# A change to a kernel

A Trainium2 kernel in Tile. Each change is traced through the code before it is run; then its result is given, and at the end why.

## The inputs

From the reference program:

~~~python
D_MODEL = 1024
BATCH = 1
SEQ = 512
DEPTH = 1
M_HEADS = 4
M_HEAD_DIM = 256
M_WIDTH = M_HEADS * M_HEAD_DIM
M_CHUNK = 64
CONV_WIDTH = 4
N_HEADS = 8
N_KV_GROUPS = 2
N_HPG = N_HEADS // N_KV_GROUPS
N_HEAD_DIM = 64
N_WIDTH = N_HEADS * N_HEAD_DIM
N_KV_WIDTH = N_KV_GROUPS * N_HEAD_DIM
CMP_BLOCK = 32
CMP_STRIDE = 16
CMP_HIDDEN = 128
SEL_BLOCK = 64
SEL_TOPK = 16
WINDOW = 512
Q_BLOCK = 128
ROPE_THETA = 500000.0
ROPE_DIM = N_HEAD_DIM // 4
NORM_EPS = 1e-6
NEG = -1e30
FORCE = 1e9
IN_SPLITS = (
    ("m_q", M_WIDTH), ("m_k", M_WIDTH), ("m_v", M_WIDTH), ("m_o", M_WIDTH), ("m_z", M_WIDTH),
    ("m_i", M_HEADS), ("m_f", M_HEADS),
    ("n_q", N_WIDTH), ("n_kc", N_KV_WIDTH), ("n_vc", N_KV_WIDTH),
    ("n_ks", N_KV_WIDTH), ("n_vs", N_KV_WIDTH), ("n_kw", N_KV_WIDTH), ("n_vw", N_KV_WIDTH),
    ("n_g", 3 * N_HEADS), ("n_z", N_WIDTH),
    ("g_a", D_MODEL), ("g_b", D_MODEL),
)
IN_WIDTH = sum(w for _, w in IN_SPLITS)
~~~

The reference program's inputs, by name, type and shape:

~~~text
x: float32 [1, 512, 1024]
positions: int32 [1, 512]
norm_g: float32 [1, 1024]
w_in: float32 [1, 1024, 8992]
conv_q_w: float32 [1, 4, 1024]
conv_q_b: float32 [1, 1024]
conv_k_w: float32 [1, 4, 1024]
conv_k_b: float32 [1, 1024]
b_igate: float32 [1, 4]
b_fgate: float32 [1, 4]
mh_norm_g: float32 [1, 1024]
cmp_pos_k: float32 [1, 32, 64]
cmp_w1_k: float32 [1, 2048, 128]
cmp_w2_k: float32 [1, 128, 64]
cmp_pos_v: float32 [1, 32, 64]
cmp_w1_v: float32 [1, 2048, 128]
cmp_w2_v: float32 [1, 128, 64]
b_nsa_gate: float32 [1, 24]
w_branch_a: float32 [1, 1024, 1024]
w_branch_b: float32 [1, 512, 1024]
w_out: float32 [1, 1024, 1024]
final_norm_g: float32 [1024]
~~~

## The kernel

This version passes the check below.

~~~python
from collections import deque
import numpy as np
import concourse.bacc as _bacc
import concourse.bass as bass
import concourse.tile as tile
from concourse import mybir
from concourse._compat import with_exitstack
from concourse.bass_utils import run_bass_kernel_spmd
F32 = mybir.dt.float32
F32R = mybir.dt.float32r
I32 = mybir.dt.int32
AF = mybir.ActivationFunctionType
OP = mybir.AluOpType
AX = mybir.AxisListType.X
T = 512
D = 1024
NT = T // 128
ND = D // 128
EPS = 1e-6
BIG = 1e30
NEGINF = -3.0e38
FILL = 4
LAG = 2
NORM_FILL = 30
MQ, MK, MV, MO, MZ, MI = 0, 1024, 2048, 3072, 4096, 5120
NQ, NKC, NVC, NKS, NVS, NKW, NVW = 5128, 5640, 5768, 5896, 6024, 6152, 6280
NG, NZ, GA, GB = 6408, 6432, 6944, 7968
NCMP = 31
CI, CTRI, CROT, CCAUS, CDM, CCM, CC01, CINV, CEND = np.cumsum(
    [0, 128, 128, 128, 512, 128, 128, 128, 8]
).tolist()
def _constants():
    c = np.zeros((128, CEND), np.float32)
    p = np.arange(128)
    c[:, CI : CI + 128] = np.eye(128)
    c[:, CTRI : CTRI + 128] = p[:, None] <= p[None, :]
    for base in (0, 64):
        for i in range(8):
            c[base + i + 8, CROT + base + i] = -1.0
            c[base + i, CROT + base + i + 8] = 1.0
    c[:, CCAUS + 384 : CCAUS + 512] = np.where(p[None, :] > p[:, None], -BIG, 0.0)
    c[:, CDM : CDM + 128] = np.where(p[:, None] > p[None, :], BIG, 0.0)
    for qb in range(NT):
        n = np.arange(32)
        ok = (16 * n[None, :] + 31 <= 128 * qb + p[:, None]) & (n[None, :] < NCMP)
        c[:, CCM + qb * 32 : CCM + qb * 32 + 32] = np.where(ok, 0.0, -BIG)
        c[:, CC01 + qb * 32 : CC01 + qb * 32 + 32] = ok
    inv = np.power(np.float32(500000.0), -np.arange(8, dtype=np.float32) * np.float32(0.125))
    c[:, CINV : CINV + 8] = inv[None, :].astype(np.float32)
    return c
@with_exitstack
def build(
    ctx, tc, x, positions, norm_g, w_in, conv_q_w, conv_q_b, conv_k_w, conv_k_b, b_igate,
    b_fgate, mh_norm_g, cmp_pos_k, cmp_w1_k, cmp_w2_k, cmp_pos_v, cmp_w1_v, cmp_w2_v,
    b_nsa_gate, w_branch_a, w_branch_b, w_out, final_norm_g, consts, out,
):
    nc = tc.nc
    pe, act, dve, pool = nc.tensor, nc.scalar, nc.vector, nc.gpsimd
    A = act.activation
    pers = ctx.enter_context(tc.tile_pool(name="pers", bufs=1))
    wp = ctx.enter_context(tc.tile_pool(name="wp", bufs=2))
    psum = ctx.enter_context(tc.tile_pool(name="psum", bufs=2, space=bass.MemoryType.PSUM))
    def bank(tag, bufs):
        return psum.tile([128, 512], F32, name=tag, tag=tag, bufs=bufs)
    PP = lambda: bank("pp", 3)
    PS = lambda: bank("ps", 2)
    PT = lambda: bank("pt", 2)
    PO = lambda: bank("po", 1)
    def f(ap):
        return ap.bitcast(F32)
    cst = pers.tile([128, CEND], F32, name="cst")
    ident = cst[:, CI : CI + 128]
    hTh = pers.tile([128, ND, T], F32R, name="hTh")
    hTl = pers.tile([128, ND, T], F32R, name="hTl")
    mhalf = pers.tile([128, 4], F32, name="mhalf")
    pool.memset(mhalf, -0.5)
    def rsqrt(pl, v, n, tag):
        r = pl.tile([128, n], F32, name=tag + "r", tag=tag + "r")
        t = pl.tile([128, n], F32, name=tag + "t", tag=tag + "t")
        pool.tensor_tensor(r, v, mhalf[:, :n], OP.pow)
        dve.tensor_tensor(t, v, r, OP.mult)
        dve.tensor_tensor(t, t, r, OP.mult)
        dve.tensor_scalar(t, t, -0.5, 1.5, OP.mult, OP.add)
        dve.tensor_tensor(r, r, t, OP.mult)
        return r
    def split(src, hi, lo, eng="a"):
        if eng == "a":
            A(hi, src, AF.Copy)
        elif eng == "p":
            pool.tensor_scalar(hi, src, 1.0, 1.0, OP.mult, OP.mult)
        else:
            dve.tensor_copy(hi, src)
        dve.tensor_tensor(lo, src, f(hi), OP.subtract)
    wv = w_in[0].rearrange("(k p) c -> p k c", p=128)
    def weights(src, eng="a"):
        nk, n = src.shape[1], src.shape[2]
        raw = wp.tile([128, nk, n], F32, name="wr", tag="wr", bufs=4)
        nc.sync.dma_start(raw, src)
        hi = wp.tile([128, nk, n], F32R, name="wh", tag="wh", bufs=3)
        lo = wp.tile([128, nk, n], F32R, name="wl", tag="wl", bufs=3)
        split(raw, hi, lo, eng)
        return hi, lo
    def wcols(c0):
        return weights(wv[:, :, c0 : c0 + 128])
    def wwide(view, c0):
        ws = [weights(view[:, k : k + 4, c0 : c0 + 256]) for k in (0, 4)]
        return (lambda k: ws[k // 4][0][:, k % 4, :]), (lambda k: ws[k // 4][1][:, k % 4, :])
    def mm3(ps, lh, ll, rh, rl, ks, start=True, stop=True):
        n = len(ks)
        for i, k in enumerate(ks):
            a, b, c, d = lh(k), ll(k), rh(k), rl(k)
            pe.matmul(ps, a, c, start=start and i == 0, stop=False)
            pe.matmul(ps, a, d, start=False, stop=False)
            pe.matmul(ps, b, c, start=False, stop=stop and i == n - 1)
    class Stream:
        def __init__(self, ahead):
            self.ahead, self.jobs, self.ready, self.cur = ahead, deque(), deque(), None
        def add(self, load, gen):
            self.jobs.append((load, gen))
        def fetch(self):
            while self.jobs and len(self.ready) < self.ahead:
                load, gen = self.jobs.popleft()
                self.ready.append((load(), gen))
        def step(self, n):
            while n:
                if self.cur is None:
                    self.fetch()
                    if not self.ready:
                        return
                    w, gen = self.ready.popleft()
                    self.cur = gen(w)
                    self.fetch()
                n -= 1
                if next(self.cur, self) is self:
                    self.cur = None
        def run(self, jobs=1):
            for _ in range(jobs):
                self.step(1)
                while self.cur is not None:
                    self.step(1)
        def drain(self):
            while self.cur is not None or self.jobs or self.ready:
                self.step(1)
    def passes(ps, lh, ll, rh, rl, nk):
        for k in range(nk):
            a, b, c, d = lh(k), ll(k), rh(k), rl(k)
            pe.matmul(ps, a, c, start=k == 0, stop=False)
            yield
            pe.matmul(ps, a, d, start=False, stop=False)
            yield
            pe.matmul(ps, b, c, start=False, stop=k == nk - 1)
            if k < nk - 1:
                yield
    def cols(c0, post, parts=1):
        def gen(w):
            ps = PP()
            n = T // parts
            for i in range(parts):
                ts = slice(i * n, i * n + n)
                yield from passes(
                    ps[:, ts], lambda k: w[0][:, k, :], lambda k: w[1][:, k, :],
                    lambda k: hTh[:, k, ts], lambda k: hTl[:, k, ts], ND,
                )
                if i < parts - 1:
                    yield
            post(ps)
        stream.add(lambda: wcols(c0), gen)
    stream = Stream(2)
    prm = pers.tile([128, 8, 11], F32, name="prm")
    cpos = pers.tile([128, 32], F32, name="cpos")
    rotR = pers.tile([128, 128], F32R, name="rotR")
    gates = pers.tile([128, NT, 24], F32, name="gates")
    li = pers.tile([128, NT, 4], F32, name="li")
    lf = pers.tile([128, NT, 4], F32, name="lf")
    ghl = pers.tile([36, T], F32R, name="ghl")
    sel = pers.tile([36, 4], F32R, name="sel")
    Fc = pers.tile([128, NT, 4], F32, name="Fc")
    cs = pers.tile([128, NT, 4], F32, name="cs")
    em = pers.tile([128, NT, 4], F32, name="em")
    nsa = tc.tile_pool(name="nsa", bufs=1)
    np_ = nsa.__enter__()
    vsw = np_.tile([128, NT, 2, 2, 2, 64], F32R, name="vsw")
    Ct = np_.tile([128, T], F32, name="Ct")
    St = np_.tile([128, T], F32, name="St")
    rp = tc.tile_pool(name="rope", bufs=2)
    rpp = rp.__enter__()
    KC = [[np_.tile([128, 2, 32], F32R, name=f"KC{g}{i}") for i in range(2)] for g in range(2)]
    VC = [np_.tile([64, 2, 2, 64], F32R, name=f"VC{g}") for g in range(2)]
    with tc.tile_pool(name="ph0", bufs=2, side="right") as p0, tc.tile_pool(
        name="small", bufs=1, side="right"
    ) as sp:
        SW = 288
        xts = [p0.tile([128, D], F32, name="xt", tag="xt", bufs=4) for _ in range(NT)]
        raw = sp.tile([128, ND, SW], F32, name="sraw")
        grow = p0.tile([1, D], F32, name="grow", bufs=1)
        act.preload_act_table_set("natural_log_exp_and_others")
        for hs in (slice(0, 512), slice(512, D)):
            nc.sync.dma_start(xts[0][:, hs], x[0, 0:128, hs])
        nc.sync.dma_start(grow, norm_g)
        nc.sync.dma_start(cst[:, :CROT], consts[:, :CROT])
        for k in (0, 4):
            ks = slice(k, k + 4)
            nc.sync.dma_start(raw[:, ks, 0:128], wv[:, ks, NVS : NVS + 128])
            nc.sync.dma_start(raw[:, ks, 128:280], wv[:, ks, NVW : NVW + 152])
            nc.sync.dma_start(raw[:, ks, 280:288], wv[:, ks, MI : MI + 8])
        for tb in range(1, NT):
            nc.sync.dma_start(xts[tb], x[0, tb * 128 : (tb + 1) * 128, :])
        one = p0.tile([1, 128], F32, name="one", bufs=1)
        pool.memset(one, 1.0)
        gB = []
        for hf in range(2):
            ps = PS()
            pe.matmul(ps, one, grow[:, hf * 512 : hf * 512 + 512], start=True, stop=True)
            gB.append(ps)
        shi = sp.tile([128, ND, SW], F32R, name="shi")
        slo = sp.tile([128, ND, SW], F32R, name="slo")
        def small_split(k):
            ks = slice(k, k + 2)
            if k % 4:
                A(shi[:, ks], raw[:, ks], AF.Copy)
            else:
                pool.tensor_scalar(shi[:, ks], raw[:, ks], 1.0, 1.0, OP.mult, OP.mult)
            eng = pool if k % 4 else dve
            eng.tensor_tensor(slo[:, ks], raw[:, ks], f(shi[:, ks]), OP.subtract)
        epst = p0.tile([128, 1], F32, name="epst", bufs=1)
        pool.memset(epst, EPS)
        ssq = p0.tile([128, NT], F32, name="ssq", bufs=1)
        rs = []
        def stats(tb):
            sq = p0.tile([128, D], F32, name="sq", tag="sq", bufs=1)
            A(sq, xts[tb], AF.Square, accum_out=ssq[:, tb : tb + 1])
            v = p0.tile([128, 1], F32, name="v", tag="v", bufs=4)
            ln = p0.tile([128, 1], F32, name="ln", tag="ln", bufs=4)
            A(ln, ssq[:, tb : tb + 1], AF.Ln, bias=epst[:, 0:1], scale=1.0 / D)
            e = pool if tb else dve
            e.tensor_scalar(v, ssq[:, tb : tb + 1], 1.0 / D, EPS, OP.mult, OP.add)
            r = p0.tile([128, 1], F32, name="r", tag="r", bufs=4)
            A(r, ln, AF.Exp, scale=-0.5)
            e.tensor_tensor(v, r, v, OP.mult)
            e.tensor_tensor(v, r, v, OP.mult)
            e.tensor_scalar(v, v, -0.5, 1.5, OP.mult, OP.add)
            e.tensor_tensor(r, r, v, OP.mult)
            rs.append(r)
        stats(0)
        small_split(0)
        small_split(2)
        for tb in range(NT):
            xt, r = xts[tb], rs[tb]
            if tb + 1 < NT:
                stats(tb + 1)
            for hf in range(2):
                hs = slice(hf * 512, hf * 512 + 512)
                dve.scalar_tensor_tensor(xt[:, hs], xt[:, hs], r[:, 0:1], gB[hf], OP.mult, OP.mult)
                ps = PT()
                for k in range(4):
                    kk = hf * 4 + k
                    pe.transpose(ps[:, k * 128 : (k + 1) * 128], xt[:, kk * 128 : (kk + 1) * 128], ident)
                ks = slice(hf * 4, hf * 4 + 4)
                ts = slice(tb * 128, (tb + 1) * 128)
                split(
                    ps.rearrange("p (k t) -> p k t", k=4), hTh[:, ks, ts], hTl[:, ks, ts]
                )
                if tb == 0 and hf == 0:
                    small_split(4)
                    small_split(6)
        cols(NKC, lambda ps: blocks(0)(ps), 2)
        cols(NVC, lambda ps: blocks(1)(ps))
        cols(NKS, lambda ps: kpost(0)(ps))
        cols(NKW, lambda ps: kpost(1)(ps))
        stream.fetch()
        gp = sp.tile([128, NT, 32], F32, name="gp")
        bif = sp.tile([128, 8], F32, name="bif")
        bng = sp.tile([128, 24], F32, name="bng")
        nc.sync.dma_start(bif[:, 0:4], b_igate[0].partition_broadcast(128))
        nc.sync.dma_start(bif[:, 4:8], b_fgate[0].partition_broadcast(128))
        nc.sync.dma_start(bng, b_nsa_gate[0].partition_broadcast(128))
        for tb in range(NT):
            ps = PP()
            mm3(
                ps[:, :SW],
                lambda k: hTh[:, k, tb * 128 : (tb + 1) * 128],
                lambda k: hTl[:, k, tb * 128 : (tb + 1) * 128],
                lambda k: shi[:, k, :], lambda k: slo[:, k, :], range(ND),
            )
            pv = ps[:, 0:256].rearrange("p (b g d) -> p b g d", b=2, g=2)
            for b in range(2):
                split(pv[:, b], vsw[:, tb, b, :, 0, :], vsw[:, tb, b, :, 1, :])
            dve.tensor_tensor(gp[:, tb, 0:24], ps[:, 256:280], bng, OP.add)
            dve.tensor_tensor(gp[:, tb, 24:32], ps[:, 280:288], bif, OP.add)
        nc.sync.dma_start(cst[:, CROT:], consts[:, CROT:])
        rows = sp.tile([11, D], F32, name="rows")
        crow = sp.tile([32, 128], F32, name="crow")
        pi = sp.tile([4, 128], I32, name="pi")
        nc.sync.dma_start(pi, positions[0].rearrange("(a b) -> a b", a=4))
        nc.sync.dma_start(crow[0:16, :], cmp_pos_k[0].rearrange("(a b) d -> a (b d)", b=2))
        nc.sync.dma_start(crow[16:32, :], cmp_pos_v[0].rearrange("(a b) d -> a (b d)", b=2))
        r0 = 0
        for a in (conv_q_w, conv_q_b, conv_k_w, conv_k_b, mh_norm_g):
            src = a[0] if len(a.shape) == 3 else a
            nc.sync.dma_start(rows[r0 : r0 + src.shape[0], :], src)
            r0 += src.shape[0]
        pool.tensor_scalar(rotR, cst[:, CROT : CROT + 128], 1.0, 1.0, OP.mult, OP.mult)
        ps = PT()
        for k in range(8):
            pe.transpose(ps[:, k * 11 : (k + 1) * 11], rows[:, k * 128 : (k + 1) * 128], ident[:11, :11])
        pe.transpose(ps[:, 96:128], crow, ident[:32, :32])
        pf = sp.tile([4, 128], F32, name="pf")
        dve.tensor_copy(pf, pi)
        pe.transpose(ps[:, 128:132], pf, ident[:4, :4])
        dve.tensor_copy(prm, ps[:, 0:88].rearrange("p (k r) -> p k r", k=8))
        dve.tensor_scalar(prm[:, :, 10], prm[:, :, 10], 0.25, None, OP.mult)
        dve.tensor_copy(cpos, ps[:, 96:128])
        posT = sp.tile([128, NT], F32, name="posT")
        dve.tensor_copy(posT, ps[:, 128:132])
        ang = sp.tile([128, 2, NT, 8], F32, name="ang")
        kk = sp.tile([128, 2, NT, 8], F32, name="kk")
        sc = sp.tile([128, 2, NT, 8], F32, name="sc")
        inv = cst[:, CINV : CINV + 8]
        for i in range(2):
            dve.tensor_tensor(
                ang[:, i], posT.unsqueeze(2).broadcast_to([128, NT, 8]),
                inv.unsqueeze(1).broadcast_to([128, NT, 8]), OP.mult,
            )
            dve.tensor_scalar(kk[:, i], ang[:, i], 1.0 / (2 * np.pi), 0.25 * i, OP.mult, OP.add)
        MAGIC = 12582912.0
        dve.tensor_scalar(kk, kk, MAGIC, -MAGIC, OP.add, OP.add)
        tp = 2 * np.pi
        c1 = np.float32(6.28125)
        c2 = np.float32(np.round((tp - float(c1)) * 2**21) / 2**21)
        c3 = np.float32(tp - float(c1) - float(c2))
        for cc in (c1, c2, c3):
            dve.scalar_tensor_tensor(ang, kk, -float(cc), ang, OP.mult, OP.add)
        dve.tensor_scalar(ang[:, 1], ang[:, 1], float(np.float32(np.pi / 2)), None, OP.add)
        dve.tensor_scalar(ang, ang, 3.1415925, -3.1415925, OP.min, OP.max)
        A(sc, ang, AF.Sin)
        cpad = sp.tile([128, NT, 2, 64], F32, name="cpad")
        spad = sp.tile([128, NT, 2, 64], F32, name="spad")
        pool.memset(cpad, 1.0)
        pool.memset(spad, 0.0)
        for g in range(2):
            for o in (0, 8):
                dve.tensor_copy(cpad[:, :, g, o : o + 8], sc[:, 1])
                dve.tensor_copy(spad[:, :, g, o : o + 8], sc[:, 0])
        for src, dst in ((cpad, Ct), (spad, St)):
            ps = PT()
            for tb in range(NT):
                pe.transpose(
                    ps[:, tb * 128 : (tb + 1) * 128], src[:, tb].rearrange("p g d -> p (g d)"), ident
                )
            A(dst, ps, AF.Copy)
        A(gates, gp[:, :, 0:24], AF.Tanh, scale=0.5)
        dve.tensor_scalar(gates, gates, 0.5, 0.5, OP.mult, OP.add)
        dve.tensor_copy(li, gp[:, :, 24:28])
        fa = sp.tile([128, NT, 4], F32, name="fa")
        fe = sp.tile([128, NT, 4], F32, name="fe")
        fz = sp.tile([128, NT, 4], F32, name="fz")
        fq = sp.tile([128, NT, 4], F32, name="fq")
        A(fa, gp[:, :, 28:32], AF.Abs)
        A(fe, fa, AF.Exp, scale=-1.0)
        dve.tensor_scalar(fz, fe, 2.0, None, OP.add)
        dve.reciprocal(fz, fz)
        dve.tensor_tensor(fz, fe, fz, OP.mult)
        dve.tensor_tensor(fq, fz, fz, OP.mult)
        dve.tensor_scalar(fa, fq, 2.0 / 17, 2.0 / 15, OP.mult, OP.add)
        for n in (13, 11, 9, 7, 5, 3, 1):
            dve.tensor_tensor(fa, fa, fq, OP.mult)
            dve.tensor_scalar(fa, fa, 2.0 / n, None, OP.add)
        dve.tensor_tensor(fz, fa, fz, OP.mult)
        dve.scalar_tensor_tensor(lf, gp[:, :, 28:32], 0.0, fz, OP.min, OP.subtract)
    ybp = ctx.enter_context(tc.tile_pool(name="ybp", bufs=1, side="right"))
    ybh = ybp.tile([128, 4, T], F32R, name="ybh")
    ybl = ybp.tile([128, 4, T], F32R, name="ybl")
    gtp = tc.tile_pool(name="gtp", bufs=1, side="right")
    gate = gtp.__enter__().tile([128, ND, T], F32, name="gate")
    for t in KC[0] + KC[1] + VC:
        pool.memset(f(t), 0.0)
    def silu2(dst, ps, pl, tag, bufs=2):
        t = pl.tile([128, T], F32, name="sl", tag=tag, bufs=bufs)
        A(t, ps, AF.Tanh, scale=0.5)
        dve.scalar_tensor_tensor(dst, t, 1.0, ps, OP.add, OP.mult)
    def gate_o(ct):
        cols(MO + ct * 128, lambda ps: A(gate[:, ct], ps, AF.Tanh, scale=0.5))
    def gate_z(ct):
        def post(ps):
            z = rpp.tile([128, T], F32, name="z", tag="z", bufs=1)
            silu2(z, ps, rpp, "slt", 1)
            dve.scalar_tensor_tensor(gate[:, ct], gate[:, ct], 1.0, z, OP.add, OP.mult)
        cols(MZ + ct * 128, post)
    def rope_a(ps):
        h = rpp.tile([128, T], F32R, name="rh", tag="rh")
        l = rpp.tile([128, T], F32R, name="rl", tag="rl")
        split(ps, h, l)
        a = rpp.tile([128, T], F32, name="ra", tag="ra")
        dve.tensor_tensor(a, ps, Ct, OP.mult)
        return h, l, a
    def rope_b(h, l, a):
        pr = PP()
        pe.matmul(pr, rotR, h, start=True, stop=False)
        pe.matmul(pr, rotR, l, start=False, stop=True)
        b = rpp.tile([128, T], F32, name="rb", tag="rb", bufs=1)
        dve.tensor_tensor(b, pr, St, OP.mult)
        dve.tensor_tensor(a, a, b, OP.add)
        return a
    cmp_pool = tc.tile_pool(name="cmp", bufs=1, side="right")
    cp = cmp_pool.__enter__()
    Xs, W1, W2, roped = [], [], [], {}
    for i, (w1, w2) in enumerate(((cmp_w1_k, cmp_w2_k), (cmp_w1_v, cmp_w2_v))):
        W1.append(cp.tile([128, 16, 128], F32, name=f"w1t{i}"))
        W2.append(cp.tile([128, 2, 64], F32, name=f"w2t{i}"))
    def blocks(i):
        def post(ps):
            w1, w2 = ((cmp_w1_k, cmp_w2_k), (cmp_w1_v, cmp_w2_v))[i]
            nc.sync.dma_start(W1[i], w1[0].rearrange("(j q) h -> q j h", q=128))
            for g in range(2):
                nc.sync.dma_start(W2[i][:, g, :], w2[0])
            Z = cp.tile([128, 2, 256], F32, name=f"Z{i}")
            for g in range(2):
                for p in range(2):
                    src = ps[g * 64 : g * 64 + 64, :].rearrange("p (u b) -> p u b", b=2)[:, :, p]
                    dst = Z[p * 64 : p * 64 + 64, g, :]
                    if p == 0:
                        A(dst, src, AF.Copy)
                    else:
                        dve.tensor_copy(dst, src)
            X = cp.tile([128, 16, 2, 32], F32, name=f"X{i}")
            pool.memset(X[:, :, :, 31:32], 0.0)
            for g in range(2):
                zz = Z[:, g, :]
                zin = bass.AP(zz.tensor, zz.offset, [zz.ap[0], [1, 16], [8, 31]])
                dve.tensor_tensor(
                    X[:, :, g, 0:31], zin,
                    cpos[:, i * 16 : i * 16 + 16].unsqueeze(2).broadcast_to([128, 16, 31]), OP.add,
                )
            Xs.append(X)
        return post
    def hidden(i):
        ph = PS()
        for j in range(16):
            pe.matmul(
                ph[:, :64], W1[i][:, j, :], Xs[i][:, j].rearrange("p g n -> p (g n)"),
                start=j == 0, stop=j == 15,
            )
        u = cp.tile([128, 64], F32, name=f"u{i}")
        u2 = cp.tile([128, 64], F32, name=f"u2{i}")
        A(u, ph[:, :64], AF.Copy)
        dve.tensor_tensor(u2, u, u, OP.mult)
        dve.tensor_scalar(u2, u2, 0.044715, 1.0, OP.mult, OP.add)
        dve.tensor_tensor(u2, u2, u, OP.mult)
        A(u2, u2, AF.Tanh, scale=float(np.sqrt(2 / np.pi)))
        dve.tensor_scalar(u2, u2, 0.5, 0.5, OP.mult, OP.add)
        dve.tensor_tensor(u, u, u2, OP.mult)
        return u
    def compress_k(hd):
        pk = PS()
        pe.matmul(pk[:, 0:64], W2[0].rearrange("p g d -> p (g d)"), hd, start=True, stop=True)
        for g in range(2):
            for hh in range(2):
                s = slice(hh * 64, hh * 64 + 64)
                split(pk[s, g * 32 : g * 32 + 32], KC[g][0][s, hh, :], KC[g][1][s, hh, :], "d")
    def compress_v(hd):
        pk = PS()
        pe.matmul(pk[:64, 0:64], hd, W2[1][:, 0, :], start=True, stop=True)
        for g in range(2):
            for hh in range(2):
                s = slice(hh * 32, hh * 32 + 32)
                split(pk[g * 32 : g * 32 + 32, 0:64], VC[g][s, hh, 0, :], VC[g][s, hh, 1, :], "d")
    KK = {}
    def keys(b, k):
        for g in range(2):
            s = slice(g * 64, g * 64 + 64)
            o = slice((1 - g) * 64, (1 - g) * 64 + 64)
            kh = np_.tile([128, T], F32R, name=f"kh{b}{g}")
            kl = np_.tile([128, T], F32R, name=f"kl{b}{g}")
            A(kh[s, :], k[s, :], AF.Copy)
            dve.tensor_tensor(kl[s, :], k[s, :], f(kh[s, :]), OP.subtract)
            A(kh[o, :], k[s, :], AF.Copy)
            dve.tensor_copy(kl[o, :], f(kl[s, :]))
            KK[b, g] = kh, kl
    heads = {}
    def queries(c):
        def post(ps):
            roped["q", c] = rope_a(ps)
        cols(NQ + c * 128, post)
    def query_heads(c):
        H, L, a = roped.pop(("q", c))
        q = rope_b(H, L, a)
        Th = []
        for hh in range(2):
            s = slice(hh * 64, hh * 64 + 64)
            o = slice((1 - hh) * 64, (1 - hh) * 64 + 64)
            t = rpp.tile([128, T], F32R, name="Th", tag=f"Th{hh}")
            A(t[s, :], q[s, :], AF.Copy)
            dve.tensor_tensor(t[o, :], q[s, :], f(t[s, :]), OP.subtract)
            Th.append(t)
        heads[c] = H, L, Th
    def kpost(b):
        def post(ps):
            roped["k", b] = rope_a(ps)
        return post
    outs = {}
    def zpath(c):
        def post(ps):
            oc = outs.pop(c)
            nz = rpp.tile([128, T], F32, name="nz", tag="z", bufs=1)
            silu2(nz, ps, rpp, "slt", 1)
            dve.scalar_tensor_tensor(oc, oc, 0.5, nz, OP.mult, OP.mult)
            split(oc, ybh[:, c, :], ybl[:, c, :])
        cols(NZ + c * 128, post)
    queries(0)
    gl_ = [(fn, ct) for ct in range(ND) for fn in (gate_o, gate_z)]
    def some(n):
        for _ in range(n):
            if gl_:
                fn, ct = gl_.pop(0)
                fn(ct)
    some(2)
    queries(1)
    some(4)
    zpath(0)
    queries(2)
    some(3)
    zpath(1)
    queries(3)
    some(4)
    zpath(2)
    some(3)
    zpath(3)
    def mgate():
        pool.memset(f(ghl), 0.0)
        pool.memset(f(sel), 0.0)
        for o in (0, 32):
            dve.tensor_copy(sel[o : o + 4, :], ident[0:4, 0:4])
        ones = np_.tile([128, 128], F32, name="ones")
        pool.memset(ones, 1.0)
        lfs = np_.tile([128, NT, 4], F32, name="lfs")
        dve.memset(lfs[:, 0], 0.0)
        for tb in range(1, NT):
            dve.tensor_tensor(lfs[:, tb], lfs[:, tb - 1], lf[:, tb - 1], OP.add)
        yield
        pg = PP()
        fl = lambda t: t.rearrange("p b h -> p (b h)")
        pe.matmul(pg[:, 0:16], cst[:, CTRI : CTRI + 128], fl(lf), start=True, stop=False)
        pe.matmul(pg[:, 0:16], ones, fl(lfs), start=False, stop=True)
        dve.tensor_copy(Fc, pg[:, 0:16].rearrange("p (b h) -> p b h", b=NT))
        dve.tensor_tensor(cs, li, Fc, OP.subtract)
        yield
        pc = PP()
        for tb in range(NT):
            pe.transpose(pc[:4, tb * 128 : tb * 128 + 128], cs[:, tb], ident)
        gx = rpp.tile([4, T], F32, name="gx", tag="rb", bufs=1)
        cT = rpp.tile([4, T], F32, name="cT", tag="z", bufs=1)
        dve.tensor_copy(cT, pc[:4, :])
        dve.tensor_tensor_scan(gx, cT, cT, 0.0, OP.max, OP.max)
        split(gx, ghl[0:4, :], ghl[32:36, :], "d")
        yield
        yield
        pm = PP()
        for tb in range(NT):
            pe.transpose(pm[:, tb * 4 : tb * 4 + 4], gx[:, tb * 128 : tb * 128 + 128], ident[:4, :4])
        dve.tensor_tensor(em, pm[:, 0:16].rearrange("p (b h) -> p b h", b=NT), Fc, OP.add)
        A(em, em, AF.Exp, scale=-1.0)
    stream.run(3)
    u0 = hidden(0)
    stream.run()
    keys(0, rope_b(*roped.pop(("k", 0))))
    u1 = hidden(1)
    stream.run()
    keys(1, rope_b(*roped.pop(("k", 1))))
    stream.step(4)
    compress_k(u0)
    query_heads(0)
    stream.step(8)
    compress_v(u1)
    cmp_pool.__exit__(None, None, None)
    ap_ = tc.tile_pool(name="att", bufs=2)
    at = ap_.__enter__()
    causal = cst[:, CCAUS : CCAUS + 512]
    POFF = [0, 128, 384, 768]
    KOFF = [0, 512, 896, 1152]
    gv = gates.rearrange("p b (h r) -> p b h r", r=3)
    cm = cst[:, CCM : CCM + 128].rearrange("p (b n) -> p b n", b=NT)
    c01 = cst[:, CC01 : CC01 + 128].rearrange("p (b n) -> p b n", b=NT)
    comp = {}
    def compressed(c):
        g = c // 2
        H, L, _ = heads[c]
        psc = PP()
        kcv = [t.rearrange("p g n -> p (g n)") for t in KC[g]]
        for qb in range(NT):
            qs = slice(qb * 128, qb * 128 + 128)
            mm3(
                psc[:, qb * 64 : qb * 64 + 64], lambda k: H[:, qs], lambda k: L[:, qs],
                lambda k: kcv[0], lambda k: kcv[1], [0],
            )
        sc = at.tile([128, NT, 2, 32], F32, name="sc", tag="sc", bufs=1)
        mx = at.tile([128, NT, 2], F32, name="mx", tag="mx")
        pscv = psc[:, 0:256].rearrange("p (b g n) -> p b g n", b=NT, g=2)
        dve.tensor_tensor(sc, pscv, cm.unsqueeze(2).broadcast_to([128, NT, 2, 32]), OP.add)
        scf = sc.rearrange("p b g n -> p (b g) n")
        mxf = mx.rearrange("p b g -> p (b g)")
        dve.tensor_reduce(mxf, scf, AX, OP.max)
        dve.tensor_tensor(scf, scf, mxf.unsqueeze(2).broadcast_to([128, 8, 32]), OP.subtract)
        A(sc, sc, AF.Exp, scale=0.125)
        dve.tensor_reduce(mxf, scf, AX, OP.add)
        dve.reciprocal(mxf, mxf)
        dve.tensor_tensor(mx, mx, gv[:, :, 2 * c : 2 * c + 2, 0], OP.mult)
        dve.tensor_tensor(scf, scf, mxf.unsqueeze(2).broadcast_to([128, 8, 32]), OP.mult)
        dve.tensor_tensor(sc, sc, c01.unsqueeze(2).broadcast_to([128, NT, 2, 32]), OP.mult)
        yield
        yield
        yield
        ptc = PP()
        for qb in range(NT):
            pe.transpose(
                ptc[:64, qb * 128 : qb * 128 + 128], sc[:, qb].rearrange("p g n -> p (g n)"), ident
            )
        pch = at.tile([64, T], F32R, name="pch", tag="pch", bufs=2)
        pcl = at.tile([64, T], F32R, name="pcl", tag="pcl", bufs=2)
        split(ptc[:64, :], pch, pcl)
        comp[c] = pch, pcl
    def score(c, hh, b, qb, P, st):
        kh, kl = KK[b, c // 2]
        n = (qb + 1) * 128
        pss = PS()
        tq = heads[c][2][hh][:, qb * 128 : qb * 128 + 128]
        pe.matmul(pss[:, :n], tq, kh[:, :n], start=True, stop=False)
        pe.matmul(pss[:, :n], tq, kl[:, :n], start=False, stop=True)
        pv = P[:, POFF[qb] : POFF[qb] + n]
        dve.tensor_tensor_reduce(
            out=pv, in0=pss[:, :n], in1=causal[:, 512 - n : 512], scale=-0.125,
            scalar=-NEGINF, op0=OP.add, op1=OP.min, accum_out=st[:, 0, qb : qb + 1],
        )
        A(pv, pv, AF.Exp, bias=st[:, 0, qb : qb + 1], scale=-1.0, accum_out=st[:, 1, qb : qb + 1])
        if qb == NT - 1:
            dve.reciprocal(st[:, 2], st[:, 1])
            dve.tensor_tensor(st[:, 2], st[:, 2], gates[:, :, (2 * c + hh) * 3 + 1 + b], OP.mult)
            for j in range(NT):
                pj = P[:, POFF[j] : POFF[j] + (j + 1) * 128]
                pool.tensor_scalar(pj, pj, st[:, 2, j : j + 1], 1.0, OP.mult, OP.mult)
    def ptrans(P, kb):
        n = 512 - kb * 128
        pt = PT()
        for qb in range(kb, NT):
            pe.transpose(
                pt[:, (qb - kb) * 128 : (qb - kb) * 128 + 128],
                P[:, POFF[qb] + kb * 128 : POFF[qb] + kb * 128 + 128], ident,
            )
        th = at.tile([128, 512], F32R, name="pth", tag="pth", bufs=3)
        tl = at.tile([128, 512], F32R, name="ptl", tag="ptl", bufs=3)
        split(pt[:, :n], th[:, :n], tl[:, :n])
        return th, tl
    def pvmul(c, b, kb, po, th, tl):
        n = 512 - kb * 128
        vl = vsw[:, kb, b, c // 2].rearrange("p h d -> p (h d)")
        pe.matmul(po[:, kb * 128 :], vl, th[:, :n], start=False, stop=False)
        pe.matmul(po[:, kb * 128 :], vl, tl[:, :n], start=False, stop=b == 1 and kb == 3)
    def collect(c, hh, po):
        s = slice(hh * 64, hh * 64 + 64)
        if hh == 0:
            outs[c] = at.tile([128, T], F32, name="oc", tag="oc")
        oc = outs[c]
        A(oc[s, :], po[64:128, :], AF.Copy)
        dve.tensor_tensor(oc[s, :], po[0:64, :], oc[s, :], OP.add)
    units = [(c, hh, b) for c in range(4) for hh in range(2) for b in range(2)]
    side = []
    def tick(n=FILL):
        stream.step(n)
        for gen in list(side):
            if next(gen, side) is side:
                side.remove(gen)
    def new_p():
        return (
            at.tile([128, 1280], F32, name="P", tag="P", bufs=2),
            at.tile([128, 3, NT], F32, name="st", tag="st", bufs=4),
        )
    side.append(compressed(0))
    cur = new_p()
    for qb in range(NT):
        score(*units[0], qb, *cur)
        tick(4)
    late = deque()
    po = None
    for i, (c, hh, b) in enumerate(units):
        nxt = new_p() if i + 1 < 16 else None
        if i % 4 == 2 and c < 3:
            query_heads(c + 1)
            side.append(compressed(c + 1))
        if i == 1:
            side.append(mgate())
        for qb in range(NT):
            if nxt:
                score(*units[i + 1], qb, *nxt)
            tick()
            if late:
                late.popleft()()
        if b == 0:
            def first(c=c, hh=hh):
                vc = VC[c // 2][:, hh].rearrange("p i d -> p (i d)")
                pe.matmul(po, vc, comp[c][0], start=True, stop=False)
                pe.matmul(po, vc, comp[c][1], start=False, stop=False)
            while late:
                late.popleft()()
            po = PO()
            first()
        for kb in range(NT):
            tt = ptrans(cur[0], kb)
            tick()
            def apply(c=c, hh=hh, b=b, kb=kb, po=po, tt=tt):
                pvmul(c, b, kb, po, *tt)
                if b == 1 and kb == 3:
                    collect(c, hh, po)
            late.append(apply)
            if len(late) > LAG:
                late.popleft()()
        cur = nxt
    while late:
        late.popleft()()
        tick(2)
    while side:
        tick(2)
    stream.drain()
    ap_.__exit__(None, None, None)
    rp.__exit__(None, None, None)
    nsa.__exit__(None, None, None)
    yap = ctx.enter_context(tc.tile_pool(name="yap", bufs=1))
    yah = yap.tile([128, ND, T], F32R, name="yah")
    yal = yap.tile([128, ND, T], F32R, name="yal")
    sgp = ctx.enter_context(tc.tile_pool(name="sgp", bufs=4))
    halves = {}
    def gate_ab(base, j):
        def post(ps):
            s = sgp.tile([128, T], F32, name="s", tag="s")
            A(s, ps, AF.Tanh, scale=0.5)
            halves[base, j] = s
        cols(base + j * 128, post)
    mlp = tc.tile_pool(name="ml", bufs=1)
    mp = mlp.__enter__()
    idr = mp.tile([128, 128], F32R, name="idr")
    dmr = mp.tile([128, 128], F32R, name="dmr")
    dve.tensor_copy(idr, ident)
    dve.tensor_copy(dmr, cst[:, CDM : CDM + 128])
    qk, vv = {}, {}
    def conv(i, h, e):
        def post(ps):
            if e == 0:
                qk[i, h] = (
                    mp.tile([128, 2, T], F32R, name=f"qkh{i}", tag=f"qkh{i}"),
                    mp.tile([128, 2, T], F32R, name=f"qkl{i}", tag=f"qkl{i}"),
                )
            hi, lo = qk[i, h]
            ct = h * 2 + e
            w = lambda j: prm[:, ct, i * 5 + j : i * 5 + j + 1]
            u = mp.tile([128, T], F32, name="u", tag="u", bufs=2)
            A(u, ps, AF.Identity, bias=w(4), scale=w(3))
            for s in (1, 2, 3):
                dve.scalar_tensor_tensor(u[:, s:], ps[:, : T - s], w(3 - s), u[:, s:], OP.mult, OP.add)
            th = mp.tile([128, T], F32, name="th", tag="th", bufs=1)
            A(th, u, AF.Tanh, scale=0.5)
            dve.scalar_tensor_tensor(u, th, 1.0, u, OP.add, OP.mult)
            split(u, hi[:, e], lo[:, e])
        cols((MQ, MK)[i] + (h * 2 + e) * 128, post)
    def values(h):
        def gen(w):
            vh = mp.tile([128, NT, 258], F32R, name="vh", tag="vh")
            vl = mp.tile([128, NT, 256], F32R, name="vl", tag="vl")
            vv[h] = vh, vl
            pool.memset(f(vh[:, :, 256:257]), 1.0)
            pool.memset(f(vh[:, :, 257:258]), 0.0)
            for tb in range(NT):
                ts = slice(tb * 128, tb * 128 + 128)
                ps = PP()
                yield from passes(
                    ps[:, :256], lambda k: hTh[:, k, ts], lambda k: hTl[:, k, ts], *w, ND
                )
                split(ps[:, :256], vh[:, tb, 0:256], vl[:, tb])
                if tb < NT - 1:
                    yield
        stream.add(lambda: wwide(wv, MV + h * 256), gen)
    for h in range(4):
        for i in range(2):
            for e in range(2):
                conv(i, h, e)
        values(h)
    gate_ab(GA, 0)
    gate_ab(GB, 0)
    gate_ab(GA, 1)
    stream.run(5)
    for h in range(4):
        (qh, ql), (kh, kl) = qk[0, h], qk[1, h]
        vh, vl = vv[h]
        pgb = PS()
        sl = sel[:, h : h + 1].broadcast_to([36, 128])
        pe.matmul(pgb, sl, ghl, start=True, stop=True)
        pgm = PS()
        pe.matmul(pgm, sl, ghl, start=True, stop=False)
        pe.matmul(pgm, idr, dmr.unsqueeze(1).broadcast_to([128, 4, 128]), start=False, stop=True)
        Dm = mp.tile([128, 1280], F32, name="Dm", tag="Dm")
        for sb in range(NT):
            o, n = KOFF[sb], 512 - sb * 128
            bias = cs[:, sb, h : h + 1]
            A(Dm[:, o : o + 128], pgm[:, sb * 128 : sb * 128 + 128], AF.Exp, bias=bias, scale=-1.0)
            if n > 128:
                A(Dm[:, o + 128 : o + n], pgb[:, (sb + 1) * 128 :], AF.Exp, bias=bias, scale=-1.0)
        Sh = mp.tile([128, 1280], F32R, name="Sh", tag="Sh")
        Sl = mp.tile([128, 1280], F32R, name="Sl", tag="Sl")
        for sb in range(NT):
            o, n = KOFF[sb], 512 - sb * 128
            pss = PS()
            ss = slice(sb * 128, sb * 128 + 128)
            mm3(
                pss[:, :n], lambda k: kh[:, k, ss], lambda k: kl[:, k, ss],
                lambda k: qh[:, k, sb * 128 :], lambda k: ql[:, k, sb * 128 :], range(2),
            )
            dv = Dm[:, o : o + n]
            dve.scalar_tensor_tensor(dv, pss[:, :n], 0.015625, dv, OP.mult, OP.mult)
            split(dv, Sh[:, o : o + n], Sl[:, o : o + n])
            stream.step(6)
        num = mp.tile([128, NT, 258], F32, name="num", tag="num")
        bs = mp.tile([128, NT, 6], F32, name="bs", tag="bs")
        mv = mp.tile([128, NT, 2], F32, name="mv", tag="mv")
        for tb in range(NT):
            po = PT()
            for sb in range(tb + 1):
                a = KOFF[sb] + (tb - sb) * 128
                lh, ll = Sh[:, a : a + 128], Sl[:, a : a + 128]
                pe.matmul(po[:, :258], lh, vh[:, sb, :], start=sb == 0, stop=False)
                pe.matmul(po[:, :256], lh, vl[:, sb, :], start=False, stop=False)
                pe.matmul(po[:, :258], ll, vh[:, sb, :], start=False, stop=sb == tb)
            A(num[:, tb], po[:, :258], AF.Copy)
            dve.bn_stats(bs[:, tb], num[:, tb, 0:256])
            dve.bn_aggr(mv[:, tb], bs[:, tb])
            stream.step(6)
        rho = mp.tile([128, NT], F32, name="rho", tag="rho")
        va = mp.tile([128, NT], F32, name="va", tag="va")
        A(rho, num[:, :, 256], AF.Abs)
        dve.tensor_tensor(rho, rho, em[:, :, h], OP.max)
        dve.reciprocal(rho, rho)
        dve.tensor_tensor(va, rho, rho, OP.mult)
        dve.tensor_tensor(va, va, mv[:, :, 1], OP.mult)
        dve.tensor_scalar(va, va, EPS, None, OP.add)
        r = rsqrt(mp, va, NT, "rl")
        dve.tensor_tensor(rho, rho, r, OP.mult)
        for tb in range(NT):
            dve.tensor_scalar(
                num[:, tb, 0:256], num[:, tb, 0:256], mv[:, tb, 0:1], rho[:, tb : tb + 1],
                OP.subtract, OP.mult,
            )
        stream.step(NORM_FILL)
        for e in range(2):
            pt = PT()
            for tb in range(NT):
                pe.transpose(
                    pt[:, tb * 128 : tb * 128 + 128], num[:, tb, e * 128 : e * 128 + 128], ident
                )
            ct = h * 2 + e
            y = mp.tile([128, T], F32, name="y", tag="u", bufs=2)
            dve.scalar_tensor_tensor(y, pt, prm[:, ct, 10:11], gate[:, ct], OP.mult, OP.mult)
            split(y, yah[:, ct], yal[:, ct])
            stream.step(6)
        while h < 3 and h + 1 not in vv:
            stream.step(1)
        if h < 3:
            stream.run()
    mlp.__exit__(None, None, None)
    gtp.__exit__(None, None, None)
    with tc.tile_pool(name="fin", bufs=1) as fp:
        meh = fp.tile([128, ND, T], F32R, name="meh")
        mel = fp.tile([128, ND, T], F32R, name="mel")
        wav = w_branch_a[0].rearrange("(k p) c -> p k c", p=128)
        wbv = w_branch_b[0].rearrange("(k p) c -> p k c", p=128)
        wov = w_out[0].rearrange("(k p) c -> p k c", p=128)
        def branch(base, j, yh, yl, nk):
            def gen(w):
                o = 0 if nk == ND else (j % 2) * 128
                ps = PP()
                yield from passes(
                    ps, lambda k: w[0][:, k, o : o + 128], lambda k: w[1][:, k, o : o + 128],
                    lambda k: yh[:, k], lambda k: yl[:, k], nk,
                )
                s = halves[base, j]
                dve.scalar_tensor_tensor(s, s, 1.0, ps, OP.add, OP.mult)
                if base == GB:
                    t = halves.pop((GA, j))
                    dve.tensor_tensor(t, t, halves.pop((GB, j)), OP.add)
                    split(t, meh[:, j], mel[:, j])
            def load():
                if nk == ND:
                    return weights(wav[:, :, j * 128 : j * 128 + 128])
                if j % 2 == 0:
                    halves["w"] = weights(wbv[:, :, j * 128 : j * 128 + 256])
                return halves["w"]
            stream.add(load, gen)
        for j in range(ND):
            if j > 1:
                gate_ab(GA, j)
            if j > 0:
                gate_ab(GB, j)
            branch(GA, j, yah, yal, ND)
            branch(GB, j, ybh, ybl, 4)
        stream.drain()
        xo = fp.tile([128, NT, D], F32, name="xo")
        nc.sync.dma_start(xo, x[0].rearrange("(b p) c -> p b c", p=128))
        fg = fp.tile([128, D], F32, name="fg")
        nc.sync.dma_start(fg, final_norm_g.partition_broadcast(128))
        tc.keep_in_program_order(act.preload_act_table_set("natural_log_exp_and_others"))
        fs = fp.tile([128, NT, 4], F32, name="fs")
        fb = fp.tile([128, NT], F32, name="fb")
        fv = fp.tile([128, NT], F32, name="fv")
        fr = fp.tile([128, NT], F32, name="fr")
        def scale_out(tb):
            part, v, r = fb[:, tb : tb + 1], fv[:, tb : tb + 1], fr[:, tb : tb + 1]
            last = fs[:, tb, 3:4]
            A(r, last, AF.Ln, bias=part, scale=1.0 / D)
            dve.scalar_tensor_tensor(v, last, 1.0 / D, part, OP.mult, OP.add)
            A(r, r, AF.Exp, scale=-0.5)
            dve.scalar_tensor_tensor(v, r, v, r, OP.mult, OP.mult)
            dve.tensor_scalar(v, v, -0.5, 1.5, OP.mult, OP.add)
            dve.tensor_tensor(r, r, v, OP.mult)
            for hf in range(2):
                hs = slice(hf * 512, hf * 512 + 512)
                if hf:
                    A(xo[:, tb, hs], xo[:, tb, hs], AF.Copy, scale=r)
                else:
                    dve.tensor_scalar(xo[:, tb, hs], xo[:, tb, hs], r, None, OP.mult)
                nc.sync.dma_start(out[0, tb * 128 : (tb + 1) * 128, hs], xo[:, tb, hs])
        for cc in range(4):
            wh, wl = wwide(wov, cc * 256)
            cs_ = slice(cc * 256, cc * 256 + 256)
            for tb in range(NT):
                ps = PP()
                ts = slice(tb * 128, tb * 128 + 128)
                mm3(
                    ps[:, :256], lambda k: meh[:, k, ts], lambda k: mel[:, k, ts],
                    wh, wl, range(ND),
                )
                xv = xo[:, tb, cs_]
                dve.scalar_tensor_tensor(xv, ps[:, :256], 0.5, xv, OP.mult, OP.add)
                jk = fp.tile([128, 256], F32, name="jk", tag="jk", bufs=2)
                A(jk, xv, AF.Square, accum_out=fs[:, tb, cc : cc + 1])
                dve.tensor_tensor(xv, xv, fg[:, cs_], OP.mult)
                if cc == 2:
                    v = fb[:, tb : tb + 1]
                    dve.tensor_reduce(v, fs[:, tb, 0:3], AX, OP.add)
                    dve.tensor_scalar(v, v, 1.0 / D, EPS, OP.mult, OP.add)
                if cc == 3:
                    scale_out(tb)
_INS = (
    "x", "positions", "norm_g", "w_in", "conv_q_w", "conv_q_b", "conv_k_w", "conv_k_b", "b_igate",
    "b_fgate", "mh_norm_g", "cmp_pos_k", "cmp_w1_k", "cmp_w2_k", "cmp_pos_v", "cmp_w1_v",
    "cmp_w2_v", "b_nsa_gate", "w_branch_a", "w_branch_b", "w_out", "final_norm_g",
)
def kernel(**inputs):
    arrays = {k: np.ascontiguousarray(np.asarray(inputs[k])) for k in _INS}
    arrays["consts"] = _constants()
    nc = _bacc.Bacc("TRN2", target_bir_lowering=False, num_devices=1)
    aps = {
        k: nc.dram_tensor(k, a.shape, mybir.dt.from_np(a.dtype), kind="ExternalInput").ap()
        for k, a in arrays.items()
    }
    out = nc.dram_tensor("out", (1, T, D), F32, kind="ExternalOutput").ap()
    with tile.TileContext(nc) as tc:
        build(tc, out=out, **aps)
    res = run_bass_kernel_spmd(nc, [arrays], core_ids=[0])
    return np.asarray(res.results[0]["out"])
~~~

## The check

Each version is built for the chip and then run in the instruction-level simulator with its race detector on. The run must end, and the outputs must be finite and agree with the reference within bounds. A version can fail by a data race, a semaphore race, a deadlock, NaN or inf, wrong values, a read of memory that it has not written, or a refusal by the build. The simulator fills memory that was never written with NaN and refuses most reads of bytes that still belong to an earlier tile. Tile gives a tile its slot at its first write; tiles of one tag take their slots in the order in which the code first writes them, while other ready work may be reordered; a deadlock over slots is found when the kernel is built.

## Change 1, to the kernel above

~~~diff
--- before.py
+++ after.py
@@ -55,7 +55,20 @@
     b_nsa_gate, w_branch_a, w_branch_b, w_out, final_norm_g, consts, out,
 ):
     nc = tc.nc
-    pe, act, dve, pool = nc.tensor, nc.scalar, nc.vector, nc.gpsimd
+    ordered = {"act", "dve"}
+    class Engine:
+        def __init__(self, eng, name):
+            self.eng, self.name = eng, name
+        def __getattr__(self, op):
+            fn = getattr(self.eng, op)
+            def call(*args, **kw):
+                ins = fn(*args, **kw)
+                if self.name in ordered:
+                    tc.keep_in_program_order(ins)
+                return ins
+            return call
+    pe, pool = nc.tensor, nc.gpsimd
+    act, dve = Engine(nc.scalar, "act"), Engine(nc.vector, "dve")
     A = act.activation
     pers = ctx.enter_context(tc.tile_pool(name="pers", bufs=1))
     wp = ctx.enter_context(tc.tile_pool(name="wp", bufs=2))
@@ -241,13 +254,27 @@
             e.tensor_scalar(v, v, -0.5, 1.5, OP.mult, OP.add)
             e.tensor_tensor(r, r, v, OP.mult)
             rs.append(r)
+        gp = sp.tile([128, NT, 32], F32, name="gp")
+        bif = sp.tile([128, 8], F32, name="bif")
+        bng = sp.tile([128, 24], F32, name="bng")
+        cols(NKC, lambda ps: blocks(0)(ps), 2)
+        cols(NVC, lambda ps: blocks(1)(ps))
+        cols(NKS, lambda ps: kpost(0)(ps))
+        cols(NKW, lambda ps: kpost(1)(ps))
+        def evacuate(tb, ps):
+            pv = ps[:, 0:256].rearrange("p (b g d) -> p b g d", b=2, g=2)
+            for b in range(2):
+                split(pv[:, b], vsw[:, tb, b, :, 0, :], vsw[:, tb, b, :, 1, :])
+            dve.tensor_tensor(gp[:, tb, 0:24], ps[:, 256:280], bng, OP.add)
+            dve.tensor_tensor(gp[:, tb, 24:32], ps[:, 280:288], bif, OP.add)
         stats(0)
         small_split(0)
         small_split(2)
+        last = None
         for tb in range(NT):
             xt, r = xts[tb], rs[tb]
-            if tb + 1 < NT:
-                stats(tb + 1)
+            ts = slice(tb * 128, (tb + 1) * 128)
+            pts = []
             for hf in range(2):
                 hs = slice(hf * 512, hf * 512 + 512)
                 dve.scalar_tensor_tensor(xt[:, hs], xt[:, hs], r[:, 0:1], gB[hf], OP.mult, OP.mult)
@@ -255,38 +282,28 @@
                 for k in range(4):
                     kk = hf * 4 + k
                     pe.transpose(ps[:, k * 128 : (k + 1) * 128], xt[:, kk * 128 : (kk + 1) * 128], ident)
+                pts.append(ps.rearrange("p (k t) -> p k t", k=4))
+            if tb + 1 < NT:
+                stats(tb + 1)
+            for hf in range(2):
                 ks = slice(hf * 4, hf * 4 + 4)
-                ts = slice(tb * 128, (tb + 1) * 128)
-                split(
-                    ps.rearrange("p (k t) -> p k t", k=4), hTh[:, ks, ts], hTl[:, ks, ts]
-                )
-                if tb == 0 and hf == 0:
-                    small_split(4)
-                    small_split(6)
-        cols(NKC, lambda ps: blocks(0)(ps), 2)
-        cols(NVC, lambda ps: blocks(1)(ps))
-        cols(NKS, lambda ps: kpost(0)(ps))
-        cols(NKW, lambda ps: kpost(1)(ps))
-        stream.fetch()
-        gp = sp.tile([128, NT, 32], F32, name="gp")
-        bif = sp.tile([128, 8], F32, name="bif")
-        bng = sp.tile([128, 24], F32, name="bng")
-        nc.sync.dma_start(bif[:, 0:4], b_igate[0].partition_broadcast(128))
-        nc.sync.dma_start(bif[:, 4:8], b_fgate[0].partition_broadcast(128))
-        nc.sync.dma_start(bng, b_nsa_gate[0].partition_broadcast(128))
-        for tb in range(NT):
-            ps = PP()
+                split(pts[hf], hTh[:, ks, ts], hTl[:, ks, ts])
+                if tb == 0:
+                    small_split(4 + 2 * hf)
+            if last is not None:
+                evacuate(tb - 1, last)
+            last = PP()
             mm3(
-                ps[:, :SW],
-                lambda k: hTh[:, k, tb * 128 : (tb + 1) * 128],
-                lambda k: hTl[:, k, tb * 128 : (tb + 1) * 128],
+                last[:, :SW], lambda k: hTh[:, k, ts], lambda k: hTl[:, k, ts],
                 lambda k: shi[:, k, :], lambda k: slo[:, k, :], range(ND),
             )
-            pv = ps[:, 0:256].rearrange("p (b g d) -> p b g d", b=2, g=2)
-            for b in range(2):
-                split(pv[:, b], vsw[:, tb, b, :, 0, :], vsw[:, tb, b, :, 1, :])
-            dve.tensor_tensor(gp[:, tb, 0:24], ps[:, 256:280], bng, OP.add)
-            dve.tensor_tensor(gp[:, tb, 24:32], ps[:, 280:288], bif, OP.add)
+            if tb == 2:
+                stream.fetch()
+                nc.sync.dma_start(bif[:, 0:4], b_igate[0].partition_broadcast(128))
+                nc.sync.dma_start(bif[:, 4:8], b_fgate[0].partition_broadcast(128))
+                nc.sync.dma_start(bng, b_nsa_gate[0].partition_broadcast(128))
+        evacuate(NT - 1, last)
+        ordered.clear()
         nc.sync.dma_start(cst[:, CROT:], consts[:, CROT:])
         rows = sp.tile([11, D], F32, name="rows")
         crow = sp.tile([32, 128], F32, name="crow")
~~~

### Trace

1. The hunks, in order.
- Hunk 1: wraps `nc.scalar` and `nc.vector` in `Engine`; each call goes through `tc.keep_in_program_order(ins)` while the name is in `ordered`. No buffers.
- Hunk 2: moves the `gp`, `bif`, `bng` tile() calls and the four `cols(...)` registrations ahead of the loop; adds `evacuate(tb, ps)`, which reads a `pp` bank, `bng`, `bif` and writes `vsw[:, tb]`, `gp[:, tb]`; moves `stats(tb + 1)` out of the loop head; adds `last`, `ts`, `pts`.
- Hunk 3: both `pt` banks are filled before either split; `stats(tb + 1)` sits between transposes and splits; `small_split(4)` and `small_split(6)` go one per `hf`; the small `mm3` joins the first loop; `evacuate(tb - 1, last)` trails by one trip; `stream.fetch()` and the three bias DMAs move under `if tb == 2`; `evacuate(NT - 1, last)` and `ordered.clear()` follow.

2. Who writes `bng` and `bif` before the first read? The only writers are `nc.sync.dma_start(bif[:, 0:4], ...)`, `nc.sync.dma_start(bif[:, 4:8], ...)` and `nc.sync.dma_start(bng, ...)`. They now stand at the end of trip `tb == 2`, after that trip's `mm3`. The readers are `dve.tensor_tensor(gp[:, tb, 0:24], ps[:, 256:280], bng, OP.add)` and the `bif` line beside it. The loop by hand:
- tb=0: `last` is None, no evacuate; mm3 into pp tile 0.
- tb=1: `evacuate(0, last)` reads `bng`, then `bif`; no DMA traced yet. mm3 into pp tile 1.
- tb=2: `evacuate(1, last)` reads both again, still ahead of the `if tb == 2` block; mm3 into pp tile 2; then the DMAs.
- tb=3: `evacuate(2, last)`, after the DMAs; mm3 into pp tile 3.
- After the loop: `evacuate(3, last)`.

In the passing code the three DMAs stood before the whole second loop, so all four reads followed the write. Now two of four pairs of reads precede it in trace order.

3. Can the scheduler put the DMA first anyway? Tile builds its dependencies from the order of accesses to a tile. The reads in `evacuate(0)` and `evacuate(1)` have no earlier writer, so they get no wait; the DMA comes later on the same tile, so it is a write after those reads. No memset or other line touches `bng` or `bif`. `bng` is [128, 24] fp32, 96 bytes a partition, `bif` 32 bytes; the first read of `bng`, in `evacuate(0)` during trip 1, meets bytes this tile has never written. Tile gives a tile its slot at its first write, and here a read is traced before that write; what the builder does with such a read is not among the printed lines.

4. Where would it go if the read were let through? With NaN fill, `gp[:, 0:2, :]` is NaN in all 32 columns. `A(gates, gp[:, :, 0:24], AF.Tanh, scale=0.5)`, `li` from `gp[:, :, 24:28]` and `lf` from `gp[:, :, 28:32]` carry it on; the `CTRI` and `ones` matmuls in `mgate` spread `lf` into `Fc`, and from there `cs`, `Dm` and `out`. The cause stays the unwritten read, which comes first.

5. `pt` banks, bufs=2. Each trip takes two tiles, one per `hf`, written by four transposes each, read by `split(pts[hf], ...)` later in the same trip. Does trip tb+1's transpose wait on something queued behind it? It needs the splits of trip tb. On ACT the order is stats(tb+1), then the `hi` copies; on DVE the two `scalar_tensor_tensor` of trip tb, then the `lo` subtracts. Both precede trip tb+1's `scalar_tensor_tensor` in program order. `stats(tb + 1)` depends only on `xts[tb + 1]`, `epst` and its own Pool chain. Two tiles in two slots, and the releases lie earlier in the trace.

6. `rs[tb]` is read at the head of trip tb; `stats(0)` runs before the loop and `stats(tb + 1)` appends during trip tb, so the index exists. Tags `v`, `ln`, `r` have bufs=4 for four calls; `sq` with bufs=1 is written only by ACT, one after another.

7. `shi`, `slo` for the earlier `mm3`. Trip 0 needs k=0..7. `small_split(0)` and `(2)` precede the loop; `4 + 2 * hf` gives 4 and 6 inside trip 0, before `last = PP()`. Slices 0:2, 2:4, 4:6, 6:8 cover all eight. `hTh[:, k, ts]` for k=0..3 and 4..7 are written by the two splits just above. The lambdas capture `ts` and are called at once inside `mm3`, so the current block is used.

8. `pp` banks, bufs=3. Tile 0 is evacuated in trip 1, tile 1 in trip 2, tile 2 in trip 3 before tile 3 is taken. At most two are live, and tile 3 reuses the slot that `evacuate(0)` freed. PSUM stays at 3+2+2+1 = 8 banks; `gB` holds both `ps` slots until trip 3's last `scalar_tensor_tensor`, and no `PS()` call lies inside the loop. Each `mm3` opens with `start=True` in its own bank, 288 columns of 512.

9. `stream.fetch()` at tb=2 loads two jobs: `wr` takes 2 of 4 slots, `wh` and `wl` 2 of 3. Only `wcols` runs; the `post` lambdas name `blocks` and `kpost`, looked up first at `stream.run(3)`, after their definitions. The ordered ACT copy and DVE subtract wait on two DMAs with free slots, so trip 3 is delayed, not blocked.

10. The wrapper. `A = act.activation` binds one `call` closure, which tests `self.name in ordered` on every use, so `ordered.clear()` frees it too. `act.preload_act_table_set(...)` in phase 0 now passes its result to `keep_in_program_order`, the form the final phase uses with `tc.keep_in_program_order(act.preload_act_table_set(...))`. `eng = pool if k % 4 else dve` and `e = pool if tb else dve` only call methods. With ACT and DVE held to trace order, every wait found in steps 5 to 9 points to an earlier traced instruction, which leaves no cycle. The ordering also fixes `evacuate(0)` on DVE ahead of the subtracts from `stream.fetch()`.

11. Operands in `evacuate` are one PSUM input plus one SBUF input on DVE, and an ACT copy from PSUM: legal for both engines. SBUF use is unchanged, as the same tiles live in the same pools.

12. Weighing. Slots, banks and index order close in steps 5 to 11. The fault of steps 2 and 3 follows from trace order and holds on every schedule: `evacuate(0, last)` in trip 1 reads `bng` and `bif` before the DMAs at the end of trip 2. A refusal at build time or a later NaN report is possible, but the printed lines show an unwritten read first. The version is expected to fail on that read of `bng`.

Verdict before the run: it reads memory that it has not written, or goes out of bounds (chance of passing: 3 in 100).

### Result

The version read memory that it had not written, or went out of bounds.

~~~text
RuntimeError: Attempt to read data for sbuf tensor bng_134 (id: 43) accessed memory that's uninitialized
~~~

## Trying a fix

Step 2 found this fault. The message's `bng_134` is the tile `bng` of that step, first read in `evacuate(0, last)`; id 43 is only the tensor's id. A repair must trace the `bng` and `bif` loads before that read; just after their tile() calls covers all four evacuations.

~~~diff
--- before.py
+++ after.py
@@ -258,4 +258,7 @@
         bif = sp.tile([128, 8], F32, name="bif")
         bng = sp.tile([128, 24], F32, name="bng")
+        nc.sync.dma_start(bif[:, 0:4], b_igate[0].partition_broadcast(128))
+        nc.sync.dma_start(bif[:, 4:8], b_fgate[0].partition_broadcast(128))
+        nc.sync.dma_start(bng, b_nsa_gate[0].partition_broadcast(128))
         cols(NKC, lambda ps: blocks(0)(ps), 2)
         cols(NVC, lambda ps: blocks(1)(ps))
@@ -300,7 +303,4 @@
             if tb == 2:
                 stream.fetch()
-                nc.sync.dma_start(bif[:, 0:4], b_igate[0].partition_broadcast(128))
-                nc.sync.dma_start(bif[:, 4:8], b_fgate[0].partition_broadcast(128))
-                nc.sync.dma_start(bng, b_nsa_gate[0].partition_broadcast(128))
         evacuate(NT - 1, last)
         ordered.clear()
~~~

All four evacuations now follow the three loads in trace order, so each first read waits for its DMA. The tiles and their sizes are unchanged and the loads wait on no compute, so no new slot or cycle arises. The `pt`, `pp` and weight slots close as counted. The remaining risk is a fault of the ordered ACT and DVE streams that the early stop hid, which looks small. Chance of passing: 90 in 100.

The patched version passed the check.

The pass confirms that, once the loads of `bng` and `bif` are traced before their reads, the check finds no other fault; the patched version was not run on a chip. The patch cures the fault, since all four evacuations now follow the loads, and adds no ordering call. It gives up only the late placement of three small loads; the wrapper, the merged loop and the `stream.fetch()` at `tb == 2` stay. Any point traced before trip 1's `evacuate` would also serve.

## Why change 1 failed

The rule, from the trace order of the code and borne out by the result: the write of the bytes that a read takes must be traced before that read, since a read with no earlier writer gets no wait. In the original kernel the three loads were traced before the whole loop that read them.

A chip would be harmed too (not run): the code adds whatever SBUF held, in place of the biases, into `gp[:, 0]` and `gp[:, 1]`, which feed `gates`, `li` and `lf`.

The trace in hindsight. Step 2 decided it. Step 3 left open what the builder does with a read traced before a tile's first write; the result settles it: the kernel was built and the simulator refused the read. The NaN path of step 4 was not reached. Step 10 rested on unprinted behaviour of `tc.keep_in_program_order`; the patched version keeps the wrapper and passes, so it builds and runs in the simulator. The `bif` read of step 2 is cured there as well.

To carry over. When a change folds a consumer into an earlier loop and moves its load under a condition such as `if tb == 2:`, run the trips by hand and check that the DMA is traced before the first read of the tile.
